# A change to a kernel

A Trainium2 kernel in raw Bass. Each change is traced through the code before it is run; then its result is given, and at the end why.

## The inputs

From the reference program:

~~~python
D_MODEL = 1024
BATCH = 1
SEQ = 512
DEPTH = 2
GDN_HEADS = 4
GDN_DK = 128
GDN_DV = 128
GDN_CONV = 4
GDN_CHUNK = 64
RWKV_HEADS = 8
RWKV_N = 64
RWKV_DECAY_LORA = 64
RWKV_AAA_LORA = 64
RWKV_GATE_LORA = 128
RWKV_LN_EPS = 64e-5
NSA_HEADS = 16
NSA_GROUPS = 2
NSA_HD = 64
CMP_LEN = 32
CMP_STRIDE = 16
CMP_HIDDEN = 256
SEL_BLOCK = 64
SEL_TOPN = 16
WINDOW = 512
NSA_QBLOCK = 64
ROPE_THETA = 500000.0
ROPE_DIM = NSA_HD // 4
D_FF = 4 * D_MODEL
NORM_EPS = 1e-6
GDN_QK_W = GDN_HEADS * GDN_DK
GDN_V_W = GDN_HEADS * GDN_DV
GDN_CONV_W = 2 * GDN_QK_W + GDN_V_W
GDN_W = GDN_CONV_W + GDN_V_W + 2 * GDN_HEADS
RWKV_W = RWKV_HEADS * RWKV_N
RWKV_IN_W = 3 * RWKV_W + RWKV_DECAY_LORA + RWKV_AAA_LORA + RWKV_GATE_LORA
AB_IN_W = GDN_W + RWKV_IN_W
AB_OUT_W = GDN_V_W + RWKV_W
NSA_KV_W = NSA_GROUPS * NSA_HD
NSA_IN_W = NSA_HEADS * NSA_HD + 6 * NSA_KV_W + 3 * NSA_HEADS
NSA_OUT_W = NSA_HEADS * NSA_HD
N_EVEN = (DEPTH + 1) // 2
N_ODD = DEPTH // 2
~~~

The reference program's inputs, by name, type and shape:

~~~text
x: float32 [1, 512, 1024]
positions: int32 [1, 512]
norm_mix_pre: float32 [2, 1024]
norm_mix_post: float32 [2, 1024]
norm_ffn_pre: float32 [2, 1024]
norm_ffn_post: float32 [2, 1024]
w_ffn_up: float32 [2, 1024, 4096]
w_ffn_down: float32 [2, 4096, 1024]
ab_w_in: float32 [1, 1024, 3848]
ab_w_out: float32 [1, 1024, 1024]
gdn_conv: float32 [1, 4, 1536]
gdn_a_log: float32 [1, 4]
gdn_dt_bias: float32 [1, 4]
gdn_norm: float32 [1, 128]
rwkv_mu: float32 [1, 1792]
rwkv_w0: float32 [1, 512]
rwkv_w2: float32 [1, 64, 512]
rwkv_a0: float32 [1, 512]
rwkv_a2: float32 [1, 64, 512]
rwkv_g2: float32 [1, 128, 512]
rwkv_k_k: float32 [1, 512]
rwkv_k_a: float32 [1, 512]
rwkv_r_k: float32 [1, 8, 64]
rwkv_ln_w: float32 [1, 512]
rwkv_ln_b: float32 [1, 512]
nsa_w_in: float32 [1, 1024, 1840]
nsa_w_out: float32 [1, 1024, 1024]
nsa_pe_k: float32 [1, 32, 64]
nsa_w1_k: float32 [1, 2048, 256]
nsa_w2_k: float32 [1, 256, 64]
nsa_pe_v: float32 [1, 32, 64]
nsa_w1_v: float32 [1, 2048, 256]
nsa_w2_v: float32 [1, 256, 64]
~~~

## The kernel

This version passes the check below. Parts that the changes do not touch are left out, as marked.

~~~python
from contextlib import ExitStack
import numpy as np
import concourse.bass as bass
from concourse import mybir
F32 = mybir.dt.float32
F32R = mybir.dt.float32r
I32 = mybir.dt.int32
ALU = mybir.AluOpType
ACT = mybir.ActivationFunctionType
AX = mybir.AxisListType
P = 128
T = 512
NT = T // P
D = 1024
KD = D // P
FF = 4096
NF = FF // P
RING = 4
GH, RH = 4, 8
RP = RH // 2
PAD = 4
# ... lines 22 to 29 left out
N_IN0 = 31
C_OUT0 = 32
# ... lines 32 to 46 left out
C_OFF, C_N = columns(CONST_PARTS)
# ... lines 48 to 55 left out
        lo, hi = C_OFF[name]
# ... lines 57 to 82 left out
        self.e, self.sem, self.base, self.n = eng, sem, 0, 0
    def link(self, ins):
        ins.then_inc(self.sem, 1)
        self.n += 1
        self.e.wait_ge(self.sem, self.base + self.n)
    def sig(self, ins, sem, value):
        ins.then_inc(sem, 1)
        self.e.wait_ge(sem, value)
# ... lines 91 to 98 left out
def program(nc, wstream, x, pos, params, consts, rows, out):
    with ExitStack() as ctx:
        sems = {}
        def sem(name):
            if name not in sems:
                sems[name] = ctx.enter_context(nc.semaphore(name))
            return sems[name]
        def sb(name, shape, dt=F32, c=ctx):
            return c.enter_context(nc.sbuf_tensor(name, shape, dt))
        bank = [ctx.enter_context(nc.psum_tensor(f"bank{i}", [P, 512], F32)) for i in range(8)]
        ring = sb("ring", [P, RING, D])
        con = sb("con", [P, C_N])
        par = sb("par", [P, P_N])
        xres = sb("xres", [P, NT, D])
        early = ExitStack()
        nrh = sb("nrh", [8, T], F32R, c=early)
        nrl = sb("nrl", [8, T], F32R, c=early)
        early.close()
        rowbuf = sb("rowbuf", [P, D])
        spare = sb("spare", [P, 1])
        spare_act = sb("spare_act", [P, 1])
# ... lines 120 to 122 left out
        def PR(name):
            return par[:, P_OFF[name][0]:P_OFF[name][1]]
        ident, ones, incl, bones = C("ident"), C("ones"), C("incl"), C("bones")
        eps = C("eps")[:, 0:1]
        ln_eps = C("eps")[:, 1:2]
        x_d = x.rearrange("(i p) d -> p i d", p=P)
        out_d = out.rearrange("(i p) d -> p i d", p=P)
        def dense(c, tag):
            return [sb(f"{n}{tag}", [P, k, w], F32R, c=c) for n, k, w in
# ... lines 132 to 147 stand in the diff
        l0p = ExitStack()
        D0 = dense(l0p, "0")
        baT = sb("baT", [2 * GH, T], c=l0p)
# ... lines 151 to 184 stand in the diff
        mh = ExitStack()
        hh = sb("hh", [P, HF, T], F32R, c=mh)
        hl = sb("hl", [P, HF, T], F32R, c=mh)
        mh.close()
        wh_o, wl_o = (sb(n, [P, RING, D], F32R, c=ml) for n in ("wh_o", "wl_o"))
        sb("rest", [P, 2 * HF * T - 2 * RING * D], c=ml)
# ... lines 191 to 201 stand in the diff
            eng.wait_ge(sem("stage_done"), 4 * n)
# ... lines 203 to 210 left out
        def stream(sp):
# ... lines 212 to 217 left out
            sp.dma_start(par[:, 0:P_EARLY], params[:, 0:P_EARLY]).then_inc(sem("par_early"), 16)
            load(2)
            sp.dma_start(par[:, P_EARLY:], params[:, P_EARLY:]).then_inc(sem("par_loaded"), 16)
            sp.dma_start(con[:, C_EARLY:], consts[:, C_EARLY:]).then_inc(sem("con_loaded"), 16)
            load(3)
            first = C_OUT0 // RING - 1
            def refill(it, c, base):
                sp.wait_ge(sem("w_lo"), it * RING + (base + c + 1))
                sp.dma_start(slot(c), wstream[bass.ds(it * RING + (base + RING + c), 1)].rearrange("a p d -> (a p) d")).then_inc(slot_sems[c], 16)
# ... lines 227 to 233 stand in the diff
        def split_hi(a, dn, c, it=0, per=0, reused=True):
            a.e.wait_ge(slot_sems[c % RING], it * (16 * per // RING) + 16 * (c // RING + 1))
            if reused:
                a.e.wait_ge(sem("w_used"), it * per + c + 1)
            a.sig(a.e.activation(dn[2][:, c % RING, :], slot(c), ACT.Copy), sem("w_hi"), it * per + c + 1)
        def used(eng, c, it=0, per=0):
            eng.wait_ge(sem("w_used"), it * per + (c + 1 + RING))
        def split_lo(v, dn, c, it=0, per=0):
            v.e.wait_ge(sem("w_hi"), it * per + c + 1)
            v.sig(v.e.tensor_tensor(dn[3][:, c % RING, :], slot(c), dn[2][:, c % RING, :].bitcast(F32), ALU.subtract), sem("w_lo"), it * per + c + 1)
# ... lines 244 to 255 left out
                ins.then_inc(sem("turned"), 1)
        def turned(dn, i, h):
            v = (slice(None), slice(4 * h, 4 * h + 4), slice(i * P, (i + 1) * P))
            return dn[0][v], dn[1][v], bank[2 * i + h][:, :].rearrange("p (k t) -> p k t", k=4)
        def norm_act(a, dn, ut):
            def high(i):
                a.e.wait_ge(sem("turned"), i + 1)
                for h in range(2):
                    hi, _, src = turned(dn, i, h)
                    a.sig(a.e.activation(hi, src, ACT.Copy), sem("high_done"), 2 * i + h + 1)
            for i in range(NT):
                if i >= 2:
                    a.e.wait_ge(sem("turned"), i - 1)
# ... lines 269 to 274 left out
        def norm_dve(v, dn, ut, row):
            def low(i):
                for h in range(2):
                    hi, lo, src = turned(dn, i, h)
                    v.e.wait_ge(sem("high_done"), 2 * i + h + 1)
# ... lines 280 to 289 left out
        def pre_in(act, c, row):
            act.dma_start(row[:, :], rows[5 + c:6 + c, :].to_broadcast([P, D])).then_inc(sem("pre_loaded"), 16)
        def row_in(act, r):
            act.dma_start(rowbuf[:, :], rows[r:r + 1, :].to_broadcast([P, D])).then_inc(sem("row_loaded"), 16)
# ... lines 294 to 359 left out
        Z_BANK = (3, 0, 1, 2)
# ... lines 361 to 373 left out
                    ins.then_inc(sem("turned"), 1)
# ... lines 375 to 383 left out
                    e.wait_ge(sem("turned"), 2 * i + h + 1)
                    e.activation(hi, src, ACT.Copy).then_inc(sem("high_done"), 1)
# ... lines 386 to 408 left out
                    e.wait_ge(sem("high_done"), 2 * i + h + 1)
# ... lines 410 to 446 left out
            def squares(j):
                pe.wait_ge(sem("sq_done"), j + 1)
                window = C("rows2")[:, 15 - 2 * j:23 - 2 * j] if j < 4 else C("row")[:, 19 - j:27 - j]
                pe.matmul(bank[6 if j < 4 else 7][0:8, :], window, sq[:, j % 2, :], start=(j in (0, 4)), stop=(j in (3, 11))).then_inc(sem("ss_ready"), 1)
            def spread_norm(j):
                if j in (0, 4):
                    pe.wait_ge(sem("inv_norm"), 1 if j == 0 else 2)
                if j == 0:
                    pe.wait_ge(sem("by_pool"), 1)
# ... lines 456 to 458 left out
                    pe.wait_ge(sem("normed"), j - 1)
                elif j == 4:
                    pe.wait_ge(sem("normed"), 4)
                    pe.wait_ge(sem("bonus_sb"), 1)
                elif j >= 8:
                    pe.wait_ge(sem("normed"), j - 3)
# ... lines 465 to 467 left out
            def bonuses():
                pe.wait_ge(sem("rk_done"), 4)
                for i in range(NT):
                    for b in range(4):
                        ins = pe.matmul(bank[4][:, i * RH + 2 * b:i * RH + 2 * b + 2], rk[:, b, i * P:(i + 1) * P], bones[:, 0:P:64],
                                        start=True, stop=True)
                ins.then_inc(sem("bonus_ready"), 1)
# ... lines 475 to 518 left out
        def proj0_dve(v):
# ... lines 520 to 563 left out
                e.wait_ge(sem("sq_done"), b + 1)
# ... lines 565 to 569 left out
                e.wait_ge(sem("root"), n)
                e.reciprocal(nr[:, :], nr[:, :]).then_inc(sem("nr_done"), 1)
            def inverse_lo(n):
                e.wait_ge(sem("nr_hi"), n)
                e.tensor_tensor(nrl[:, :], nr[:, :], nrh[:, :].bitcast(F32), ALU.subtract).then_inc(sem("inv_norm"), 1)
# ... lines 575 to 578 left out
                    v.sig(e.tensor_tensor(kkT[:, j, :], kkT[:, j, :], n, ALU.mult), sem("normed"), j + 1)
                    e.scalar_tensor_tensor(aT[:, j, :], kkT[:, j, :], -1.0, aT[:, j, :], ALU.mult, ALU.mult)
                elif j < 8:
                    e.scalar_tensor_tensor(F(j - 4), F(j - 4), float(P) ** -0.5, n, ALU.mult, ALU.mult).then_inc(sem("normed"), 1)
                else:
                    e.tensor_tensor(F(j - 4), F(j - 4), n, ALU.mult).then_inc(sem("normed"), 1)
# ... lines 585 to 619 left out
            for c in range(NTB + 2, N_IN0):
                split_lo(v, D0, c)
                if c == NTB + 2:
# ... lines 623 to 631 stand in the diff
            e.tensor_copy(spread[:, 4:12, :], ident[:, 0:8].unsqueeze(2).to_broadcast([P, 8, P])).then_inc(sem("by_pool"), 1)
            for j, p in enumerate(MIXED):
# ... lines 634 to 636 left out
                    e.wait_ge(sem("shifted"), j - 1)
# ... lines 638 to 643 stand in the diff
                e.activation(sq[:, j % 2, :], src, ACT.Square).then_inc(sem("sq_done"), 1)
# ... lines 645 to 648 left out
            def a_gate():
                for b in range(4):
                    e.wait_ge(sem("a_ready"), b + 1)
                    e.activation(aT[:, b, :], bank[4 + b][:, :], ACT.Sigmoid, bias=PR("a0")[:, b:b + 1]).then_inc(sem("a_done"), 1)
# ... lines 653 to 668 left out
            def root(n):
                e.wait_ge(sem("ss_ready"), 4 if n == 1 else 12)
                if n == 2:
                    e.wait_ge(sem("inv_norm"), 1)
                e.activation(nr[:, :], bank[6 if n == 1 else 7][0:8, :], ACT.Sqrt, bias=eps[0:8]).then_inc(sem("root"), 1)
            def root_hi(n):
                e.wait_ge(sem("nr_done"), n)
                if n == 2:
                    e.wait_ge(sem("spread"), 4)
                e.activation(nrh[:, :], nr[:, :], ACT.Copy).then_inc(sem("nr_hi"), 1)
# ... lines 679 to 681 left out
            for p in range(NTB):
# ... lines 683 to 710 left out
                if SLOT[p] is None:
                    e.activation(baT[:, :], bank[p % 4][0:8, :], ACT.Copy).then_inc(sem("fT_in"), 1)
                else:
# ... lines 714 to 722 stand in the diff
            return slice(n * P, (n + 1) * P)
        def b4(i):
            return bank[i][:, :].rearrange("p (h c) -> p h c", h=4)
# ... lines 726 to 741 left out
        def event(n, lv, gr):
# ... lines 743 to 750 stand in the diff
                    e.wait_ge(sem("gbc_ready"), n)
                e.tensor_copy(gB[:, :, :], gs[:, n, 0, :].unsqueeze(2).to_broadcast([P, GH, P])).then_inc(sem("gB_in"), 1)
# ... lines 753 to 756 left out
            def level_a(n, lv):
                for part, (lo, hi) in enumerate(((0, 2), (2, 3), (3, 6))):
                    if lv == 1 and part == 0:
                        e.wait_ge(sem("qk_masked"), 2 * n + 2)
                    elif lv == 1:
                        e.wait_ge(sem("sc_sb"), RH * n + (2 if part == 1 else RH))
                    if lv > 2 or n:
                        e.wait_ge(sem("x_ready"), event(n, lv - 2, part // 2))
                    src = Ds[:, n % 2] if part == 0 else SC[n % 2][:, 2 * lo - 4:2 * hi - 4, 0:P]
                    dst = Ac[:, lv % 2, lo:hi, :].rearrange("p a c -> p (a c)")
                    e.tensor_copy(as_half(dst, lv), half_of(src, lv, 1)).then_inc(sem("ac_in"), 1)
            gates(0)
            decays(0)
            for k in range(NT):
# ... lines 771 to 782 stand in the diff
                    ins = pe.transpose(bank[dst][:, q * P:(q + 1) * P], src(q), ident)
                ins.then_inc(sem("pre_turned"), 1)
            def gates(n):
                pe.wait_ge(sem("gB_in"), n + 1)
                if n:
                    pe.wait_ge(sem("vrt_sb"), n)
# ... lines 789 to 817 left out
            def scores(n, p):
# ... lines 819 to 821 left out
                if p < 2:
# ... lines 823 to 828 stand in the diff
                        lhs = aT[r, p, tok(n)] if a == 0 else fT[r, KRB + p, tcol(n)]
# ... lines 830 to 833 left out
            def turn_nb(n):
                pe.wait_ge(sem("sc_sb"), RH * n + 7)
# ... lines 836 to 866 left out
                        pe.wait_ge(sem("o_done" if g else "s_done"), n)
# ... lines 868 to 879 left out
            def turn_t(n):
                for g in range(3):
                    pe.wait_ge(sem("t_sb"), even(n, LEVELS - 1, min(g, 1)))
# ... lines 883 to 888 stand in the diff
                pe.wait_ge(sem("vrt_sb"), min(m + 2, NT))
# ... lines 890 to 918 left out
                if not last:
                    for h in range(GH):
                        ins = pe.matmul(bank[3][:, h * P:(h + 1) * P], lws[:, m, h * P:(h + 1) * P], VN[:, h, :], start=True, stop=True)
# ... lines 922 to 927 stand in the diff
                pe.wait_ge(sem("ub_sb"), m + 1)
                if m:
                    for p in range(RP):
# ... lines 931 to 936 left out
                ins.then_inc(sem("yr_ready"), 1)
                if not last:
                    for h in range(RH):
                        p, r = h // 2, slice(64 * (h % 2), 64 * (h % 2) + 64)
                        dst = bank[6][r, 64 * p:64 * p + 64]
# ... lines 942 to 947 stand in the diff
# ... lines 948 to 955 left out
            for k in range(NT):
# ... lines 957 to 961 left out
                if ahead:
# ... lines 963 to 968 stand in the diff
# ... lines 969 to 975 left out
# ... lines 976 to 981 stand in the diff
# ... lines 982 to 992 left out
# ... lines 993 to 1000 stand in the diff
                    e.wait_ge(sem("cum_ready"), 2 * n + c + 1)
                    e.activation(exq[:, 2 * c:2 * c + 2, :], two, ACT.Exp)
                    e.activation(exn[:, 2 * c:2 * c + 2, :], two[:, :, P:2 * P], ACT.Exp, scale=-1.0)
# ... lines 1004 to 1024 left out
                e.activation(fT[:, VRB:VRB + 4, tcol(n)], b4(6), ACT.Copy).then_inc(sem("vrt_sb"), 1)
            def level_u(n, lv):
                for g in range(2):
                    e.wait_ge(sem("t_sb"), even(n, lv - 1, g))
                    src = half_of(trio(Ti, g).rearrange("p a b c -> p (a b) c"), lv, 1)
                    e.activation(as_half(trio(Tc, g).rearrange("p a c -> p (a c)"), lv), src, ACT.Copy).then_inc(sem("tc_sb"), 1)
                for g in range(2):
                    e.wait_ge(sem("u_turned"), event(n, lv, g))
                    e.activation(trio(U, g), b4(3 + g)[:, 0:3, :], ACT.Copy).then_inc(sem("u_sb"), 1)
# ... lines 1034 to 1058 left out
            for k in range(NT):
# ... lines 1060 to 1066 left out
                level_u(k, 2)
# ... lines 1068 to 1083 stand in the diff
            same = C("same").rearrange("p (l c) -> p l c", l=LEVELS - 1)
# ... lines 1085 to 1113 left out
            def level_x(n, lv):
                for g in range(2):
                    e.wait_ge(sem("x_ready"), event(n, lv, g))
                    m = same[:, lv - 1, :].unsqueeze(1).to_broadcast([P, 3, 64])
                    e.tensor_tensor(trio(Xb, g), bank[g][:, 0:192].rearrange("p (a c) -> p a c", a=3), m, ALU.mult).then_inc(sem("x_sb"), 1)
            def level_t(n, lv):
                for g in range(2):
                    e.wait_ge(sem("y_ready"), event(n, lv, g))
                    for q in range(2):
# ... lines 1123 to 1128 stand in the diff
                    vt = fT[:, VB + h, tcol(m)]
                    ins = e.scalar_tensor_tensor(vt, b4(3)[:, h, :], gcol(m, 2, h), vt, ALU.mult, ALU.add)
                ins.then_inc(sem("vv_done"), 1)
            def recur(m):
                last = m == NT - 1
# ... lines 1134 to 1143 left out
                if m:
                    e.wait_ge(sem("o1_sb"), m)
                    e.tensor_tensor(o, b4(4), o, ALU.subtract).then_inc(sem("o_done"), 1)
# ... lines 1147 to 1153 stand in the diff
                    e.wait_ge(sem("p_ready"), m + 1)
# ... lines 1155 to 1171 left out
            for k in range(NT):
# ... lines 1173 to 1184 left out
                if ahead:
# ... lines 1186 to 1191 stand in the diff
                level_t(k, 3)
                if ahead:
                    scores(k + 1, 0)
                level_x(k, 4)
# ... lines 1196 to 1310 stand in the diff
            ins.then_inc(sem("tile_done"), 1)
            for k in range(KD):
# ... lines 1313 to 1320 left out
        def o_ready(eng, first, n, i, h):
            if i < NT - 1 or h == 0:
                eng.wait_ge(sem("tile_done"), 7 * (n // 2) + i + 1)
            else:
# ... lines 1325 to 1336 stand in the diff
                    post_half(a, i, h, bank[2 * i + h][:, :], "o_sq", 4 * n + 2 * i + h + 1)
# ... lines 1338 to 1352 left out
            ahead_hi(a, first + KD + 3, first + 3)
# ... lines 1354 to 1361 stand in the diff
            e.wait_ge(sem("pre_loaded"), 16 * (n + 2))
            def scaled(i, h):
                return ffo[:, i, half(h)]
            def scale(i):
# ... lines 1366 to 1656 left out
            a.e.dma_start(posi[:, :], pos).then_inc(sem("aux_loaded"), 16)
# ... lines 1658 to 1663 left out
            e.wait_ge(sem("aux_loaded"), 48)
# ... lines 1665 to 1683 left out
        def prep_pool(g):
            for kv in range(2):
                for gr in range(KG):
                    src = f1[:, :, KC + kv * KVW + gr * HD:KC + kv * KVW + (gr + 1) * HD].unsqueeze(2).to_broadcast([P, NT, 2, HD])
                    g.sig(g.e.tensor_copy(dup[:, kv, gr], src), sem("dup_done"), 2 * kv + gr + 1)
            g.sig(g.e.memset(X2[:, :, :, T - 1:], 0.0), sem("zeroed"), 1)
# ... lines 1690 to 1925 left out
        def att_pool(g):
            e = g.e
            e.memset(yat[:, :, :], 0.0)
            e.memset(vx[:, :, :, :, HD:], 1.0)
            for b, v0 in enumerate((VS, VW)):
                ins = e.tensor_copy(vx[:, :, b, :, 0:HD], f1[:, :, v0:v0 + KVW].rearrange("p k (g d) -> p k g d", d=HD))
            ins.then_inc(sem("v_in"), 1)
# ... lines 1933 to 1988 left out
        def att_act(a):
            e = a.e
            def exps(g, i):
                w = (i + 1) * P
                e.wait_ge(sem("s_max"), NT * g + max(i, 1) + 1)
                e.activation(pb[:, i, 0:w], s_of(i), ACT.Exp, bias=nmax[:, g % 2, i:i + 1]).then_inc(sem("p_sb"), 1)
            for i in range(NT):
                exps(0, i)
            for g in range(NG):
                cmp_act(a, g)
                turned_out(e, g, 1)
                turned_out(e, g, 2)
                for i in range(NT):
                    if i == 2:
                        turned_out(e, g, 3)
                    if g + 1 < NG:
                        exps(g + 1, i)
# ... lines 2006 to 2036 left out
        def yturn_pe(pe):
            for i in range(NT):
                for k in range(KD):
                    ins = pe.transpose(bank[2 * i + k // 4][:, (k % 4) * P:(k % 4 + 1) * P], yat[:, i, k * P:(k + 1) * P], ident)
                ins.then_inc(sem("turned"), 1)
        def yturn_act(a):
            for i in range(NT):
                a.e.wait_ge(sem("turned"), 12 + i + 1)
                for h in range(2):
                    hi, _, src = turned(DM, i, h)
                    a.sig(a.e.activation(hi, src, ACT.Copy), sem("high_done"), 16 + 2 * i + h + 1)
        def yturn_dve(v):
            for i in range(NT):
                for h in range(2):
                    v.e.wait_ge(sem("high_done"), 16 + 2 * i + h + 1)
                    hi, lo, src = turned(DM, i, h)
                    v.link(v.e.tensor_tensor(lo, src, hi.bitcast(F32), ALU.subtract))
        block = ctx.enter_context(nc.Block())
        @block.sync
        def _(sp):
            stream(sp)
        @block.gpsimd
        def _(pool):
# ... lines 2060 to 2062 left out
            meet(pool, 1)
            proj0_pool(g)
# ... lines 2065 to 2078 stand in the diff
            pe.wait_ge(sem("con_early"), 16)
            norm_pe0(pe)
# ... lines 2081 to 2100 stand in the diff
        def _(act):
# ... lines 2102 to 2105 left out
            meet(act, 1)
# ... lines 2107 to 2127 stand in the diff
            for i in range(NT):
                act.wait_ge(sem("x_new"), 24 + 2 * i + 2)
                act.dma_start(out_d[:, i, :], xres[:, i, :]).then_inc(sem("x_moved"), 16)
            act.wait_ge(sem("x_moved"), 16 * NT)
        @block.vector
        def _(dve):
            v = Chain(dve, sem("dve_chain"))
            norm_dve0(v)
            meet(dve, 1)
# ... lines 2137 to 2155 stand in the diff
    k, n = w.shape[0] // P, w.shape[1] // cols
# ... lines 2157 to 2199 left out
    rows = _np.stack([w["norm_mix_post"][0], w["norm_ffn_post"][0], w["norm_mix_post"][1], w["norm_ffn_post"][1],
                      _np.concatenate([w["rwkv_ln_w"][0], w["rwkv_ln_b"][0]]),
                      w["norm_mix_pre"][0], w["norm_ffn_pre"][0], w["norm_mix_pre"][1], w["norm_ffn_pre"][1]])
# ... lines 2203 to 2215 left out
~~~

## The check

Each version is built for the chip and then run in the instruction-level simulator with its race detector on. The run must end, and the outputs must be finite and agree with the reference within bounds. A version can fail by a data race, a semaphore race, a deadlock, NaN or inf, wrong values, a read of memory that it has not written, or a refusal by the build. The simulator fills memory that was never written with NaN and refuses most reads of bytes that still belong to an earlier tile.

## Change 1, to the kernel above

~~~diff
--- before.py
+++ after.py
@@ -132,16 +132,17 @@
                     (("uh", KD, T), ("ul", KD, T), ("wh", RING, D), ("wl", RING, D))]
         l0 = ExitStack()
         fT = sb("fT", [P, 26, PAD + T], c=l0)
+        gst = sb("gst", [P, 4, 16], c=l0)
+        gs = sb("gs", [P, NT, 7, GH], c=l0)
+        bonus = sb("bonus", [P, NT, RH], c=l0)
+        hst = sb("hst", [P, 5, NT, RH], c=l0)
         early = ExitStack()
         spread = sb("spread", [P, 12, P], F32R, c=early)
         nr = sb("nr", [8, T], c=early)
         early.close()
         z = sb("z", [P, NT, 512], c=l0)
         lws = sb("lws", [P, NT, 512], c=l0)
-        gst = sb("gst", [P, 4, 16], c=l0)
-        gs = sb("gs", [P, NT, 7, GH], c=l0)
         QB, KB, VB, RB, KRB, VRB, WA, GD = 0, 4, 8, 12, 16, 20, 24, 25
-        bonus = sb("bonus", [P, NT, RH], c=l0)
         kkT = sb("kkT", [P, 4, T], c=l0)
         aT = sb("aT", [P, 4, T], c=l0)
         sq0 = kkT[:, :, :].rearrange("p (a b) t -> p a (b t)", a=2)
@@ -151,34 +152,27 @@
         tmpc = sb("tmpc", [P, 2, T], c=l0p)
         l0p.close()
         l0t = ExitStack()
+        Ti = sb("Ti", [P, 6, 2, P], c=l0t)
         exq = sb("exq", [P, RP, 2 * P], c=l0t)
-        exn = sb("exn", [P, RP, P], c=l0t)
         est = sb("est", [P, NT, 2, RP], c=l0t)
         e12 = sb("e12", [P, RP], c=l0t)
         RA = sb("RA", [P, 2, RP, 2, P], c=l0t)
-        Xb = sb("Xb", [P, 6, 64], c=l0t)
-        U = sb("U", [P, 6, P], c=l0t)
-        Ti = sb("Ti", [P, 6, 2, P], c=l0t)
         TT = sb("TT", [P, 12, P], c=l0t)
-        gB = sb("gB", [P, GH, P], c=l0t)
         Dn = sb("Dn", [P, 2, GH, P], c=l0t)
-        Ds = sb("Ds", [P, 2, GH, P], c=l0t)
         S = sb("S", [P, GH, P], c=l0t)
         Sr = sb("Sr", [P, RP, P], c=l0t)
         VN = sb("VN", [P, GH, P], c=l0t)
         Wb = sb("Wb", [P, 512], c=l0t)
         Ub = sb("Ub", [P, 512], c=l0t)
+        exn = sb("exn", [P, RP, P], c=l0t)
+        Xb = sb("Xb", [P, 6, 64], c=l0t)
+        U = sb("U", [P, 6, P], c=l0t)
+        gB = sb("gB", [P, GH, P], c=l0t)
+        Ds = sb("Ds", [P, 2, GH, P], c=l0t)
         Ac = sb("Ac", [P, 2, 6, P], c=l0t)
         Tc = sb("Tc", [P, 6, P], c=l0t)
-        SC = [x[:, :, :].rearrange("p a (b c) -> p (a b) c", b=2) for x in (xres, ring)]
+        SC = [x[:, :, :].rearrange("p a (b c) -> p (a b) c", b=2) for x in (ring, xres)]
         l0t.close()
-        l0m = ExitStack()
-        o_n = sb("o_n", [P, NT, 512], c=l0m)
-        y_n = sb("y_n", [P, NT, 512], c=l0m)
-        t1 = sb("t1", [P, NT, 512], c=l0m)
-        t2 = kkT
-        hst = sb("hst", [P, 8, NT, RH], c=l0m)
-        l0m.close()
         l0.close()
         ml = ExitStack()
         HF = NF // 2
@@ -191,11 +185,12 @@
         wh_m, wl_m = (sb(n, [P, RING, D], F32R, c=ml) for n in ("wh_m", "wl_m"))
         ffo = sb("ffo", [P, NT, D], c=ml)
         prerow = sb("prerow", [P, D], c=ml)
+        hraw = sb("hraw", [P, 2, T], c=ml)
+        sb("apart", [P, 1120], c=ml)
         uh_m, ul_m = (sb(n, [P, KD, T], F32R, c=ml) for n in ("uh_m", "ul_m"))
         DM = [uh_m, ul_m, wh_m, wl_m]
         DO = [uh_m, ul_m, wh_o, wl_o]
         DD = [uh_m, ul_m] + [x[:, :, :].rearrange("p (a b) t -> p a (b t)", a=RING) for x in (uh_m, ul_m)]
-        hraw = sb("hraw", [P, 2, T], c=ml)
         ml.close()
         def meet(eng, n):
             eng.drain().then_inc(sem("stage_done"), 1)
@@ -227,7 +222,7 @@
             for c in range(RING, C_OUT0):
                 sp.wait_ge(sem("w_lo"), c - RING + 1)
                 sp.dma_start(slot(c), wstream[stored(c)]).then_inc(slot_sems[c % RING], 16)
-            sp.wait_ge(sem("yr_ready"), NT)
+            sp.wait_ge(sem("yr_ready"), NT - 1)
             with sp.Fori(0, N_CHUNK // RING - 1 - first) as it:
                 for c in range(RING):
                     refill(it, c, first * RING)
@@ -623,9 +618,6 @@
                     shift(NTB - 1)
                 for j in range(4):
                     normed(4 + 4 * (c - NTB - 2) + j)
-            used(v.e, N_IN0)
-            for i in range(0, NT, 2):
-                e.tensor_copy(z[:, i, :], bank[Z_BANK[i]][:, :])
         def proj0_pool(g):
             e = g.e
             e.tensor_copy(spread[:, 0:4, :].rearrange("p b (h c) -> p (b h) c", h=2), ident[:, 0:8].unsqueeze(2).to_broadcast([P, 8, 64]))
@@ -638,6 +630,7 @@
                 e.tensor_tensor(tmpd[:, j % 2, :], fT[:, b, PAD - 1:PAD - 1 + T], F(b), ALU.subtract).then_inc(sem("diff"), 1)
         def proj0_act(a):
             e = a.e
+            e.dma_start(rowbuf[:, :], rows[4:5, :].to_broadcast([P, D])).then_inc(sem("aux_loaded"), 16)
             def square(j, src):
                 if j >= 2:
                     e.wait_ge(sem("ss_ready"), j - 1)
@@ -714,9 +707,10 @@
                     e.activation(F(SLOT[p]), bank[p % 4][:, :], ACT.Copy).then_inc(sem("fT_in"), 1)
             for c in range(NTB + 2, N_IN0):
                 split_hi(a, D0, c)
+            e.activation(spare_act[:, :], eps, ACT.Silu)
             used(e, N_IN0)
-            for i in range(1, NT, 2):
-                e.activation(z[:, i, :], bank[Z_BANK[i]][:, :], ACT.Copy)
+            for i in range(NT):
+                e.activation(z[:, i, :], bank[Z_BANK[i]][:, :], ACT.Silu)
         def tcol(n):
             return slice(PAD + n * P, PAD + (n + 1) * P)
         def tok(n):
@@ -743,8 +737,39 @@
             return X_PER * n + 2 * (lv - 1) + gr + 1
         def trio(x, gr):
             return x[:, 3 * gr:3 * gr + 3]
+        def heads8(x):
+            return x.rearrange("p b (c d) -> p b c d", c=2)
+        def o_of(m):
+            return fT[:, QB:QB + 4, tcol(m)]
+        def y_of(m):
+            return fT[:, RB:RB + 4, tcol(m)]
+        def b_of(m):
+            return fT[:, KRB:KRB + 4, tcol(m)]
+        def o_squares(m):
+            return fT[:, KB:KB + 4, tcol(m)]
+        def y_squares(m):
+            return fT[:, VB:VB + 4, tcol(m)]
+        def per_head(k, m):
+            return hst[:, k, m, :].rearrange("p (b c) -> p b c", c=2).unsqueeze(3).to_broadcast([P, 4, 2, 64])
         def chunk_pool(g):
             e = g.e
+            def bonuses(m):
+                if m < NT - 1:
+                    e.wait_ge(sem("p_ready"), m + 1)
+                else:
+                    e.wait_ge(sem("vrt_sb"), NT)
+                if m == 0:
+                    e.wait_ge(sem("aux_loaded"), 16)
+                w = bonus[:, m, :].rearrange("p (b c) -> p b c", c=2).unsqueeze(3).to_broadcast([P, 4, 2, 64])
+                g.link(e.tensor_tensor(heads8(b_of(m)), heads8(fT[:, VRB:VRB + 4, tcol(m)]), w, ALU.mult))
+                g.sig(e.tensor_tensor(b_of(m), b_of(m), rowbuf[:, 512:1024].rearrange("p (b c) -> p b c", b=4), ALU.add), sem("by_pool"), 1 + m + 1)
+            def gated(m):
+                e.wait_ge(sem("o_done"), m + 1)
+                e.wait_ge(sem("sq_done"), 12 + 2 * m + 1)
+                g.link(e.tensor_tensor(o_of(m), o_of(m), z[:, m, :].rearrange("p (b c) -> p b c", b=4), ALU.mult))
+            def scaled_o(m):
+                e.wait_ge(sem("inv_norm"), 3 + m // 3)
+                g.sig(e.tensor_tensor(o_of(m), o_of(m), hst[:, 1, m, 0:GH].unsqueeze(2).to_broadcast([P, GH, P]), ALU.mult), sem("by_pool"), 5 + m + 1)
             e.memset(Sr[:, :, :], 0.0).then_inc(sem("state_init"), 1)
             def gates(n):
                 if n:
@@ -771,12 +796,24 @@
                 ahead = k + 1 < NT
                 if ahead:
                     gates(k + 1)
-                for lv in (1, 2, 3):
-                    level_a(k, lv)
+                level_a(k, 1)
+                level_a(k, 2)
+                if k:
+                    bonuses(k - 1)
+                level_a(k, 3)
                 if ahead:
                     decays(k + 1)
-                for lv in (4, 5, 6):
-                    level_a(k, lv)
+                else:
+                    bonuses(k)
+                level_a(k, 4)
+                level_a(k, 5)
+                level_a(k, 6)
+                if k:
+                    gated(k - 1)
+            for m in range(NT - 1):
+                scaled_o(m)
+            gated(NT - 1)
+            scaled_o(NT - 1)
         def chunk_pe(pe):
             def turn(dst, src):
                 for q in range(4):
@@ -823,6 +860,8 @@
                     pe.wait_ge(sem("qk_masked"), 2 * n + p + 1)
                 if p >= 2:
                     pe.wait_ge(sem("sc_sb"), RH * n + 2 * (p - 1))
+                if p == 1 and n >= 2:
+                    pe.wait_ge(sem("normed"), 12 + n - 1)
                 for a, src in enumerate((aT, fT)):
                     for h in (2 * p, 2 * p + 1):
                         r = slice(64 * (h % 2), 64 * (h % 2) + 64)
@@ -883,6 +922,19 @@
                     for q in range(4):
                         ins = pe.transpose(bank[g][:, q * P:(q + 1) * P], Ti[:, 2 * g + q // 2, q % 2, :], ident)
                     ins.then_inc(sem("tt_turned"), 1)
+            def gate_product(m):
+                if m == NT - 1:
+                    pe.wait_ge(sem("normed"), 12 + m)
+                pe.matmul(bank[2][:, :], fT[:, GD, tcol(m)], PR("g2"), start=True, stop=True).then_inc(sem("g_ready"), 1)
+            def turn_o(m):
+                pe.wait_ge(sem("m_sb"), m + 1)
+                pe.wait_ge(sem("by_pool"), 5 + m + 1)
+                if m == 2:
+                    pe.wait_ge(sem("o_low"), 1)
+                for x, b in ((o_of(m), OB[m]), (y_of(m), OB[m] + 1)):
+                    for q in range(4):
+                        ins = pe.transpose(bank[b][:, q * P:(q + 1) * P], x[:, q, :], ident)
+                ins.then_inc(sem("turned"), 1)
             def recur(m):
                 last = m == NT - 1
                 hv = lambda x, p, h: x[:, VRB + p, PAD + m * P + 64 * (h % 2):PAD + m * P + 64 * (h % 2) + 64]
@@ -922,6 +974,8 @@
                     ins.then_inc(sem("s_ready"), 1)
                 if m:
                     pe.wait_ge(sem("o1_sb"), m)
+                if last:
+                    turn_o(0)
                 for h in range(GH):
                     ins = pe.matmul(bank[4][:, h * P:(h + 1) * P], Dn[:, m % 2, h, :], VN[:, h, :], start=True, stop=True)
                 ins.then_inc(sem("o2_ready"), 1)
@@ -942,6 +996,9 @@
                         pe.matmul(dst, aT[:, p, m * P + r.start:m * P + r.stop], Ub[:, 64 * h:64 * h + 64], start=True, stop=False)
                         ins = pe.matmul(dst, fT[:, KRB + p, PAD + m * P + r.start:PAD + m * P + r.stop], hv(fT, p, h), start=False, stop=True)
                     ins.then_inc(sem("p_ready"), 1)
+                if last:
+                    turn_o(1)
+                    turn_o(2)
             pe.wait_ge(sem("state_init"), 1)
             gates(0)
             cumulate(0)
@@ -963,6 +1020,8 @@
                     gates(k + 1)
                     cumulate(k + 1)
                 level_y(k, 1)
+                if k:
+                    gate_product(k - 1)
                 if ahead:
                     turn_v(k + 1)
                     turn_k(k + 1)
@@ -976,6 +1035,8 @@
                 level_y(k, 3)
                 if ahead:
                     scores(k + 1, 1)
+                else:
+                    gate_product(k)
                 level_x(k, 4)
                 if ahead:
                     scores(k + 1, 2)
@@ -993,8 +1054,33 @@
                 level_y(k, 6)
                 turn_t(k)
             recur(NT - 1)
+            return turn_o
+        OB = (0, 2, 0, 6)
+        def high_o(a, m):
+            a.e.wait_ge(sem("turned"), 8 + m + 1)
+            for h in range(2):
+                hi, _, src = turned_o(m, h)
+                a.sig(a.e.activation(hi, src, ACT.Copy, scale=PR("gnorm") if h == 0 else 1.0), sem("high_done"), 8 + 2 * m + h + 1)
+        def low_o(v, m):
+            for h in range(2):
+                v.e.wait_ge(sem("high_done"), 8 + 2 * m + h + 1)
+                hi, lo, src = turned_o(m, h)
+                ins = v.e.scalar_tensor_tensor(lo, src, PR("gnorm") if h == 0 else 1.0, hi.bitcast(F32), ALU.mult, ALU.subtract)
+                v.link(ins) if h == 0 else v.sig(ins, sem("o_low"), m + 1)
+        def turned_o(m, h):
+            w = (slice(None), slice(4 * h, 4 * h + 4), tok(m))
+            return DM[0][w], DM[1][w], b4(OB[m] + h)
         def chunk_act(a):
             e = a.e
+            def squares(m):
+                e.wait_ge(sem("o_done"), m + 1)
+                a.sig(e.activation(o_squares(m), o_of(m), ACT.Square), sem("sq_done"), 12 + 2 * m + 1)
+                e.wait_ge(sem("y_done"), m + 1)
+                a.sig(e.activation(y_squares(m), y_of(m), ACT.Square), sem("sq_done"), 12 + 2 * m + 2)
+            def roots(n, tiles):
+                e.wait_ge(sem("ss_sb"), n)
+                a.link(e.activation(hst[:, 0, tiles, 0:GH], hst[:, 0, tiles, 0:GH], ACT.Sqrt, bias=eps, scale=1.0 / P))
+                a.sig(e.activation(hst[:, 3, tiles, :], hst[:, 3, tiles, :], ACT.Sqrt, bias=ln_eps, scale=1.0 / 64), sem("root"), 2 + n)
             def exps(n):
                 for c in range(2):
                     two = bank[5 + c][:, :].rearrange("p (b t) -> p b t", b=2)
@@ -1068,16 +1154,39 @@
                 if ahead:
                     values(k + 1)
                     keys(k + 1)
-                for lv in (3, 4, 5):
-                    level_u(k, lv)
+                level_u(k, 3)
+                if k:
+                    squares(k - 1)
+                level_u(k, 4)
+                level_u(k, 5)
                 if ahead:
                     turned_nb(k + 1)
                     turned_kt(k + 1)
                 level_u(k, 6)
                 if ahead:
                     turned_vr(k + 1)
+                else:
+                    roots(1, slice(0, 3))
                 turned_t(k)
             recur(NT - 1)
+            def split_o(k):
+                split_hi(a, [None, None] + list(o_weights(C_OUT0 + k, C_OUT0)), C_OUT0 + k, reused=False)
+            split_o(0)
+            high_o(a, 0)
+            split_o(1)
+            high_o(a, 1)
+            squares(NT - 1)
+            e.dma_start(xres[:, :, :], x_d).then_inc(sem("aux_loaded"), 16)
+            pre_in(e, 1, prerow)
+            high_o(a, 2)
+            roots(2, slice(3, 4))
+            split_o(2)
+            split_o(3)
+            e.wait_ge(sem("normed"), 12 + NT)
+            row_in(e, 0)
+            high_o(a, 3)
+            for k in range(4, KD):
+                split_o(k)
         def chunk_dve(v):
             e = v.e
             tri = con[:, C_OFF["strict"][0]:C_OFF["incl"][1]].unsqueeze(1).to_broadcast([P, 2, 2 * P])
@@ -1123,6 +1232,27 @@
                         t = half_of(trio(Ti, g)[:, :, q, :], lv, 0)
                         ins = e.tensor_tensor(t, as_half3(bank[3 * q + g][:, 0:192], lv), t, ALU.add)
                     ins.then_inc(sem("t_sb"), 1)
+            A = fT[:, WA, PAD:].rearrange("p (b c) -> p b c", b=4)
+            def gate_parts(m):
+                e.wait_ge(sem("g_ready"), m + 1)
+                e.wait_ge(sem("by_pool"), 1 + m + 1)
+                v.link(e.tensor_tensor(A, b4(2), rowbuf[:, 0:512].rearrange("p (b c) -> p b c", b=4), ALU.mult))
+                v.sig(e.tensor_tensor(b_of(m), b4(2), b_of(m), ALU.mult), sem("normed"), 12 + m + 1)
+            def square_sums(m):
+                e.wait_ge(sem("sq_done"), 12 + 2 * m + 1)
+                v.link(e.tensor_reduce(hst[:, 0, m, 0:GH], o_squares(m), AX.X, ALU.add))
+                e.wait_ge(sem("sq_done"), 12 + 2 * m + 2)
+                ins = e.tensor_reduce(hst[:, 3, m, :].rearrange("p (b c) -> p b c", c=2), heads8(y_squares(m)), AX.X, ALU.add)
+                v.sig(ins, sem("ss_sb"), m - 1) if m >= 2 else v.link(ins)
+            def weighted(m):
+                v.link(e.tensor_tensor(y_of(m), y_of(m), A, ALU.mult))
+            def inverses(n, tiles):
+                e.wait_ge(sem("root"), 2 + n)
+                v.link(e.reciprocal(hst[:, 1, tiles, 0:GH], hst[:, 0, tiles, 0:GH]))
+                v.sig(e.reciprocal(hst[:, 4, tiles, :], hst[:, 3, tiles, :]), sem("inv_norm"), 2 + n)
+            def finished(m):
+                v.link(e.tensor_tensor(heads8(y_of(m)), heads8(y_of(m)), per_head(4, m), ALU.mult))
+                v.sig(e.tensor_tensor(y_of(m), y_of(m), b_of(m), ALU.add), sem("m_sb"), m + 1)
             def corrected(m):
                 e.wait_ge(sem("ks_ready"), m)
                 for h in range(GH):
@@ -1147,7 +1277,9 @@
                 else:
                     e.tensor_copy(o, b4(4)).then_inc(sem("o_done"), 1)
                 e.wait_ge(sem("yr_ready"), m + 1)
-                e.tensor_copy(fT[:, RB:RB + 4, tcol(m)], b4(5)).then_inc(sem("y_done"), 1)
+                y = heads8(b4(5))
+                v.link(e.tensor_reduce(hst[:, 2, m, :].rearrange("p (b c) -> p b c", c=2), y, AX.X, ALU.add))
+                e.scalar_tensor_tensor(heads8(y_of(m)), per_head(2, m), -1.0 / 64, y, ALU.mult, ALU.add).then_inc(sem("y_done"), 1)
                 if not last:
                     e.wait_ge(sem("cum_read"), 2 * m + 4)
                     v.link(e.tensor_tensor(e12[:, :], est[:, m, 1, :], est[:, m + 1, 0, :], ALU.mult))
@@ -1186,6 +1318,8 @@
                     scaled(k + 1)
                 level_x(k, 2)
                 level_t(k, 2)
+                if k:
+                    gate_parts(k - 1)
                 level_x(k, 3)
                 if ahead:
                     products(k + 1)
@@ -1196,115 +1330,63 @@
                 if ahead:
                     scores(k + 1, 1)
                 level_t(k, 4)
+                if k:
+                    square_sums(k - 1)
                 if ahead:
                     scores(k + 1, 2)
                 level_x(k, 5)
+                if k:
+                    weighted(k - 1)
                 if ahead:
                     scores(k + 1, 3)
+                else:
+                    gate_parts(k)
                 level_t(k, 5)
                 level_x(k, 6)
                 level_t(k, 6)
+            inverses(1, slice(0, 3))
             corrected(NT - 1)
+            for m in range(NT - 1):
+                finished(m)
             recur(NT - 1)
-        def tile4(x, i):
-            return x[:, i, :].rearrange("p (b c) -> p b c", b=4)
-        def o_of(i):
-            return fT[:, QB:QB + 4, PAD + i * P:PAD + (i + 1) * P]
-        def v_of(i):
-            return fT[:, VRB:VRB + 4, PAD + i * P:PAD + (i + 1) * P]
-        def out0_pool(g):
-            e = g.e
-            e.wait_ge(sem("aux_loaded"), 16)
-            for i in range(NT):
-                vt = v_of(i)
-                w = bonus[:, i, :].rearrange("p (b c) -> p b c", c=2).unsqueeze(3).to_broadcast([P, 4, 2, 64])
-                vh = vt.rearrange("p b (c d) -> p b c d", c=2)
-                g.link(e.tensor_tensor(vh, vh, w, ALU.mult))
-                g.sig(e.tensor_tensor(vt, vt, rowbuf[:, 512:1024].rearrange("p (b c) -> p b c", b=4), ALU.add), sem("by_pool"), 1 + i + 1)
-            e.wait_ge(sem("inv_norm"), 3)
-            e.wait_ge(sem("z_silu"), 1)
-            for i in range(NT):
-                g.link(e.tensor_tensor(tile4(o_n, i), o_of(i), hst[:, 1, i, 0:GH].unsqueeze(2).to_broadcast([P, GH, P]), ALU.mult))
-                g.sig(e.tensor_tensor(o_n[:, i, :], o_n[:, i, :], z[:, i, :], ALU.mult), sem("by_pool"), 5 + i + 1)
-        def out0_act(a):
-            e = a.e
-            e.dma_start(rowbuf[:, :], rows[4:5, :].to_broadcast([P, D])).then_inc(sem("aux_loaded"), 16)
-            for i in range(NT):
-                e.activation(tile4(t2, i), o_of(i), ACT.Square).then_inc(sem("sq_done"), 1)
-            a.link(e.activation(z[:, :, :], z[:, :, :], ACT.Silu))
-            e.sem_inc(sem("z_silu"), 1)
-            for i in range(NT):
-                e.wait_ge(sem("normed"), 12 + i + 1)
-                e.activation(t1[:, i, :], y_n[:, i, :], ACT.Square).then_inc(sem("sq_done"), 1)
-            e.wait_ge(sem("ss_sb"), 1)
-            a.link(e.activation(hst[:, 0, :, 0:GH], hst[:, 0, :, 0:GH], ACT.Sqrt, bias=eps, scale=1.0 / P))
-            a.sig(e.activation(hst[:, 3, :, :], hst[:, 3, :, :], ACT.Sqrt, bias=ln_eps, scale=1.0 / 64), sem("root"), 3)
-            for i in range(NT):
-                e.wait_ge(sem("turned"), 8 + i + 1)
-                for h in range(2):
-                    hi, _, src = turned(DM, i, h)
-                    a.sig(e.activation(hi, src, ACT.Copy, scale=PR("gnorm") if h == 0 else 1.0), sem("high_done"), 8 + 2 * i + h + 1)
-        def out0_dve(v):
-            e = v.e
-            hd = lambda x: x.rearrange("p b (c d) -> p b c d", c=2)
-            h8 = lambda k, i: hst[:, k, i, :].rearrange("p (b c) -> p b c", c=2)
-            w3 = lambda x: x.unsqueeze(3).to_broadcast([P, 4, 2, 64])
-            for i in range(NT):
-                y = fT[:, RB:RB + 4, PAD + i * P:PAD + (i + 1) * P]
-                v.link(e.tensor_reduce(h8(2, i), hd(y), AX.X, ALU.add))
-                v.link(e.tensor_scalar(h8(2, i), h8(2, i), 1.0 / 64, None, ALU.mult))
-                v.sig(e.tensor_tensor(hd(tile4(y_n, i)), hd(y), w3(h8(2, i)), ALU.subtract), sem("normed"), 12 + i + 1)
-                e.wait_ge(sem("sq_done"), 12 + i + 1)
-                v.link(e.tensor_reduce(hst[:, 0, i, 0:GH], tile4(t2, i), AX.X, ALU.add))
-            for i in range(NT):
-                e.wait_ge(sem("sq_done"), 16 + i + 1)
-                ins = e.tensor_reduce(h8(3, i), hd(tile4(t1, i)), AX.X, ALU.add)
-                v.link(ins) if i < NT - 1 else v.sig(ins, sem("ss_sb"), 1)
-            e.wait_ge(sem("root"), 3)
-            v.sig(e.reciprocal(hst[:, 1, :, 0:GH], hst[:, 0, :, 0:GH]), sem("inv_norm"), 3)
-            v.link(e.reciprocal(hst[:, 4, :, :], hst[:, 3, :, :]))
-            e.wait_ge(sem("aux_loaded"), 16)
-            e.wait_ge(sem("g_ready"), 1)
-            for i in range(NT):
-                yn = tile4(y_n, i)
-                v.link(e.tensor_tensor(hd(yn), hd(yn), w3(h8(4, i)), ALU.mult))
-                v.link(e.tensor_tensor(y_n[:, i, :], y_n[:, i, :], rowbuf[:, 0:512], ALU.mult))
-                e.wait_ge(sem("by_pool"), 1 + i + 1)
-                v.link(e.tensor_tensor(yn, yn, v_of(i), ALU.add))
-                v.sig(e.tensor_tensor(y_n[:, i, :], bank[4 + i][:, :], y_n[:, i, :], ALU.mult), sem("m_sb"), i + 1)
-            for i in range(NT):
-                for h in range(2):
-                    e.wait_ge(sem("high_done"), 8 + 2 * i + h + 1)
-                    hi, lo, src = turned(DM, i, h)
-                    v.link(e.scalar_tensor_tensor(lo, src, PR("gnorm") if h == 0 else 1.0, hi.bitcast(F32), ALU.mult, ALU.subtract))
-        def out0_pe(pe):
-            for i in range(NT):
-                ins = pe.matmul(bank[4 + i][:, :], fT[:, GD, PAD + i * P:PAD + (i + 1) * P], PR("g2"), start=True, stop=True)
-            ins.then_inc(sem("g_ready"), 1)
-            for i in range(NT):
-                pe.wait_ge(sem("m_sb"), i + 1)
-                pe.wait_ge(sem("by_pool"), 5 + i + 1)
-                for q in range(4):
-                    pe.transpose(bank[2 * i][:, q * P:(q + 1) * P], o_n[:, i, q * P:(q + 1) * P], ident)
-                for q in range(4):
-                    ins = pe.transpose(bank[2 * i + 1][:, q * P:(q + 1) * P], y_n[:, i, q * P:(q + 1) * P], ident)
-                ins.then_inc(sem("turned"), 1)
+            def split_o(k):
+                split_lo(v, [None, None] + list(o_weights(C_OUT0 + k, C_OUT0)), C_OUT0 + k)
+            split_o(0)
+            low_o(v, 0)
+            low_o(v, 1)
+            split_o(1)
+            square_sums(NT - 1)
+            weighted(NT - 1)
+            low_o(v, 2)
+            inverses(2, slice(3, 4))
+            finished(NT - 1)
+            split_o(2)
+            split_o(3)
+            low_o(v, 3)
+            for k in range(4, KD):
+                split_o(k)
         def o_weights(c, first):
             return DM[2:] if c - first < RING else DO[2:]
-        def oproj_pe(pe, first, n):
+        def oproj_pe(pe, first, n, turn_o=None):
             mh, ml_ = DM[:2]
+            if n == 0:
+                pe.wait_ge(sem("o_low"), 3)
             def product(i, h, k):
                 c = first + k
                 wh, wl = o_weights(c, first)
                 t = slice(i * P, (i + 1) * P)
                 return mm3(pe, bank[2 * i + h][:, :], mh[:, k, t], ml_[:, k, t], wh[:, c % RING, half(h)], wl[:, c % RING, half(h)], k == 0, k == KD - 1)
             for k in range(KD):
+                if n == 0 and k == 4:
+                    turn_o(3)
                 weights(pe, first + k)
                 for i in range(2):
                     for h in range(2):
                         ins = product(i, h, k)
                     if k == KD - 1:
                         ins.then_inc(sem("tile_done"), 1)
+            if n == 0:
+                pe.wait_ge(sem("o_low"), 4)
             for h in range(2):
                 for k in range(KD):
                     ins = product(2, h, k)
@@ -1325,12 +1407,11 @@
                 used(eng, first + KD - 1)
         def oproj_act(a, n, first):
             e = a.e
-            if n == 0:
-                e.dma_start(xres[:, :, :], x_d).then_inc(sem("aux_loaded"), 16)
-            row_in(e, n)
-            pre_in(e, n + 1, prerow)
-            for k in range(KD):
-                split_hi(a, [None, None] + list(o_weights(first + k, first)), first + k, reused=False)
+            if n:
+                row_in(e, n)
+                pre_in(e, n + 1, prerow)
+                for k in range(KD):
+                    split_hi(a, [None, None] + list(o_weights(first + k, first)), first + k, reused=False)
             def post(i):
                 for h in range(2):
                     o_ready(e, first, n, i, h)
@@ -1354,8 +1435,9 @@
             high_out(a, DM, n, 3)
         def oproj_dve(v, n, first):
             e = v.e
-            for k in range(KD):
-                split_lo(v, [None, None] + list(o_weights(first + k, first)), first + k)
+            if n:
+                for k in range(KD):
+                    split_lo(v, [None, None] + list(o_weights(first + k, first)), first + k)
             if n == 0:
                 e.wait_ge(sem("aux_loaded"), 32)
             e.wait_ge(sem("row_loaded"), 16 * (n + 1))
@@ -2065,14 +2147,11 @@
             meet(pool, 2)
             chunk_pool(g)
             meet(pool, 3)
-            out0_pool(g)
+            prep_pool(g)
             meet(pool, 4)
+            att_pool(g)
             meet(pool, 5)
-            prep_pool(g)
             meet(pool, 6)
-            att_pool(g)
-            meet(pool, 7)
-            meet(pool, 8)
         @block.tensor
         def _(pe):
             pe.sem_inc(sem("w_used"), RING)
@@ -2081,20 +2160,17 @@
             meet(pe, 1)
             proj0_pe(pe)
             meet(pe, 2)
-            chunk_pe(pe)
-            meet(pe, 3)
-            out0_pe(pe)
-            meet(pe, 4)
-            oproj_pe(pe, C_OUT0, 0)
+            turn_o = chunk_pe(pe)
+            oproj_pe(pe, C_OUT0, 0, turn_o)
             mlp_pe(pe, C_MLP0, 0)
             proj1_pe(pe)
+            meet(pe, 3)
+            prep_pe(pe)
+            meet(pe, 4)
+            att_pe(pe)
             meet(pe, 5)
-            prep_pe(pe)
+            yturn_pe(pe)
             meet(pe, 6)
-            att_pe(pe)
-            meet(pe, 7)
-            yturn_pe(pe)
-            meet(pe, 8)
             oproj_pe(pe, C_OUT1, 2)
             mlp_pe(pe, C_MLP1, 1)
         @block.scalar
@@ -2107,21 +2183,18 @@
             proj0_act(a)
             meet(act, 2)
             chunk_act(a)
-            meet(act, 3)
-            out0_act(a)
-            meet(act, 4)
             oproj_act(a, 0, C_OUT0)
             row_in(act, 1)
             pre_in(act, 2, prerow)
             mlp_act(a, C_MLP0, 0)
             proj1_act(a)
+            meet(act, 3)
+            prep_act(a)
+            meet(act, 4)
+            att_act(a)
             meet(act, 5)
-            prep_act(a)
+            yturn_act(a)
             meet(act, 6)
-            att_act(a)
-            meet(act, 7)
-            yturn_act(a)
-            meet(act, 8)
             oproj_act(a, 2, C_OUT1)
             row_in(act, 3)
             mlp_act(a, C_MLP1, 1)
@@ -2137,19 +2210,16 @@
             proj0_dve(v)
             meet(dve, 2)
             chunk_dve(v)
-            meet(dve, 3)
-            out0_dve(v)
-            meet(dve, 4)
             oproj_dve(v, 0, C_OUT0)
             mlp_dve(v, C_MLP0, 0)
             proj1_dve(v)
+            meet(dve, 3)
+            prep_dve(v)
+            meet(dve, 4)
+            att_dve(v)
             meet(dve, 5)
-            prep_dve(v)
+            yturn_dve(v)
             meet(dve, 6)
-            att_dve(v)
-            meet(dve, 7)
-            yturn_dve(v)
-            meet(dve, 8)
             oproj_dve(v, 2, C_OUT1)
             mlp_dve(v, C_MLP1, 1)
 def chunks_of(w, cols, kper):
~~~

### Trace

1. The diff, hunk by hunk.
 - `gst`, `gs`, `bonus` move ahead of `spread`/`nr`; `hst` shrinks to [P,5,NT,RH] and moves into `l0`.
 - `l0t` is reordered; `SC` becomes `(ring, xres)`; `o_n`, `y_n`, `t1` go; `hraw` moves and a pad `apart` is added.
 - `stream` waits `yr_ready` NT-1 instead of NT.
 - `proj0_dve` loses its `z` copies; `proj0_act` writes all of `z` with Silu, and gains a DMA into `rowbuf` as its first line.
 - `chunk_pool`, `chunk_pe`, `chunk_act`, `chunk_dve` take over the `out0_*` work (semaphores `by_pool`, `sq_done`, `normed`, `ss_sb`, `root`, `inv_norm`, `m_sb`, `turned`, `high_done`, new `o_low`).
 - `oproj_*` drop their n == 0 preamble; two stages go, and `meet` numbers are shifted.

2. `meet` numbers. Printed bodies: pool, PE, ACT and DVE all call 2, 3, 4, 5, 6 in order, with 1 before. `eng.wait_ge(sem("stage_done"), 4 * n)` needs four arrivals per stage, and all four engines supply them. This closes.

3. `z` over `spread` and `nr`. `spread` is 12·128·4 = 6144 bytes, `nr` 512·4 = 2048, together 8192; `z` is 4·512·4 = 8192 and starts where `spread` started. Could the Silu writes hit live bytes? `used(e, N_IN0)` waits for `w_used` 31+1+4 = 36, the PE being past chunk 31, and the PE's `spread_norm` waits `inv_norm` 2, after `inverse_lo(2)` has read `nr`. The last readers precede the write.

4. The same idiom stands earlier: `early = ExitStack()`, `nrh` and `nrl` as [8, T] F32R, `early.close()`, then `rowbuf = sb("rowbuf", [P, D])`. In bytes per partition: `nrh` 2048, `nrl` 2048, sum 4096; `rowbuf` 1024·4 = 4096. The closed stack hands the space back, so `rowbuf[:, 0:512]` is `nrh` and `rowbuf[:, 512:1024]` is `nrl` on partitions 0 to 7. Who uses them now in the same stage?
 - New first line of `proj0_act`: `e.dma_start(rowbuf[:, :], rows[4:5, :]...).then_inc(sem("aux_loaded"), 16)`. It writes all 128 partitions.
 - Still in `proj0_act`: `root_hi(n)` does `e.activation(nrh[:, :], nr[:, :], ACT.Copy)`, for n = 1 and 2.
 - Still in `proj0_dve`: `inverse_lo(n)` writes `nrl`.
 - The PE reads both for the norm spread; `root_hi(2)` waits `spread` 4 for those reads.
 In the version before, the DMA was in `out0_act`, after `meet(act, 3)`, well past the last use of `nrh`.

5. Is there a wait between the DMA and `root_hi(1)`? `root_hi` waits `nr_done`, whose chain is `ss_ready` 4, `root`, `nr_done`: squares, matmuls and a reciprocal, none depending on `aux_loaded`. `inverse_lo` waits `nr_hi` only. The printed wait on `aux_loaded` for this transfer is the pool's `if m == 0: e.wait_ge(sem("aux_loaded"), 16)` in `bonuses(0)`, one stage later. Issuing the DMA from ACT's own queue gives no completion order: the Trainium skill's DMA page says that the ordering a kernel author has is the completion semaphore's full count. So the DMA's write and ACT's write of `nrh`, and DVE's write of `nrl`, share bytes with nothing ordering them.

6. What if the DMA lands first in time? Then `root_hi` and `inverse_lo` replace the group-norm weight and bias on partitions 0 to 7. `gate_parts` multiplies by `rowbuf[:, 0:512]` and `bonuses` adds `rowbuf[:, 512:1024]`, so tokens 0 to 7 of each 128-token tile take inverse norms and their low parts in place of weights. No later DMA reloads row 4 before those reads. Values would be wrong even without a race report; the race is met earlier, in stage 2.

7. `SC` swap. Tile 0 and 2 now use `ring`, tiles 1 and 3 `xres`. `refill` waits `yr_ready` 3, given by `recur(2)` on the PE, the last product of tile 2. Tile 3's scores are in `xres`, whose reload by `e.dma_start(xres[:, :, :], x_d)` comes after `high_o(a, 1)`, which needs `turned` 10, from `turn_o(1)`, after the PE's `yr_ready` increment of tile 3. Ordered.

8. Semaphore counts. `by_pool`: 1 from `proj0_pool`, then `bonuses` 0..3 give 2..5, `scaled_o` 0..3 give 6..9; pool order is bonuses 0, 1, 2, 3, then scaled 0, 1, 2, gated 3, scaled 3. `sq_done` runs 13..20 and `normed` 13..16. `ss_sb` takes 1 at m = 2 and 2 at m = 3; `root` 3 and 4; `inv_norm` 3 and 4, and `3 + m // 3` gives 3, 3, 3, 4. `high_done` 8+2m+h+1 gives 9..16. All are monotone with a single incrementing engine at a time.

9. Could the tail deadlock? PE `turn_o(0)` in `recur(3)` waits `m_sb` 1 and `by_pool` 6. `m_sb` 1 comes from `finished(0)`, placed before DVE's `recur(3)`, and needs `inverses(1)`, from `roots(1)`, fed by `square_sums(2)`. `by_pool` 6 needs `gated(2)`: `o_done` 3, `sq_done` 17, both given during tile 3. No cycle appears. `turn_o(2)` waits `o_low` 1, from `low_o(0)`, which needs DVE past `recur(3)`; the PE has issued `yr_ready` by then. `turn_o(3)` at k == 4 waits work that DVE issues after `split_o(1)`. Closed.

10. Aliasing of `uh_m`. In `ml`: 65536 + 32768 + 16384 + 4096 + 4096 + 4480 = 127360. If nothing unseen lies between `aT` and `l0t`, `l0t` starts near 87904 and `Ub` ends near 126960, so `uh_m` lies over `exn`, `Xb`, `U` and later tensors, which die by tile 3's `level_u`/`turned_t`. The layout appears intended; the omitted lines decide the rest.

11. Weighing. The tail machinery is ordered where printed. The DMA moved into `proj0_act` overlaps `nrh` and `nrl` in time and bytes, and no printed wait orders it. The race on `rowbuf` bytes comes first on every schedule; the corrupted weights would follow only if no race were reported. The forecast is a data race.

Verdict before the run: it fails with a data race (chance of passing: 6 in 100).

### Result

The version failed with a data race.

~~~text
RaceCondition: Single-core race (core 0)
WRITE(nrh) without proper synchronization with prior op WRITE(rowbuf) that updates aux_loaded to 16, but this WRITE only waited on aux_loaded >= 0. The prior op is SDMA packets on HWDGE queue of Activation (qActDynamicHW) engines 0,1,2,3,4,5,6,7,8,9,10,11,12,13,14,15 (#2 on engine 0).
Prior Instruction I-10001 : ACT DMACopy wait:S[stage_done]>=4 out=[dt.float32@rowbuf_set:[[1024, 128], [1, 1024]]] in=[dt.float32@in_rows_dram_set+4096:[[0, 128], [1, 1024]]] queue=qActDynamicHW mode=Copy oob_is_err=True cce_op=AluOpType.bypass single_packet=False ant_dge_precooked=True  update:S[aux_loaded]+=16
Current Instruction I-10133 : ACT Activation wait:S[nr_done]>=1 out=[dt.float32r@nrh_set:[[512, 8], [1, 512]]] in=[dt.float32@nr_set:[[512, 8], [1, 512]], 0, 1, 0] func=ActivationFunctionType.Copy  update:S[nr_hi]++1
~~~

## Trying a fix

Steps 4 and 5 found this: I-10001 is the `rowbuf` load, I-10133 is `root_hi(1)` writing `nrh` after `nr_done` 1, with no `aux_loaded` wait. The load must follow every `nrh`/`nrl` use; the start of `chunk_act`, behind `meet(act, 2)`, supplies that.

~~~diff
--- before.py
+++ after.py
@@ -631,5 +631,4 @@
         def proj0_act(a):
             e = a.e
-            e.dma_start(rowbuf[:, :], rows[4:5, :].to_broadcast([P, D])).then_inc(sem("aux_loaded"), 16)
             def square(j, src):
                 if j >= 2:
@@ -1073,4 +1072,5 @@
         def chunk_act(a):
             e = a.e
+            e.dma_start(rowbuf[:, :], rows[4:5, :].to_broadcast([P, D])).then_inc(sem("aux_loaded"), 16)
             def squares(m):
                 e.wait_ge(sem("o_done"), m + 1)
~~~

`meet(act, 2)` puts the load after all engines' use of `nrh` and `nrl`. The pool still waits for `aux_loaded` 16 before reading `rowbuf`, and `by_pool` carries that order to `gate_parts`. Counts and space stay the same, since the `xres` load still makes 32. The risk is a second fault in the merged tail that the early race hid; the printed waits and byte totals close there, so passing is likely. Chance of passing: 82 in 100.

The patched version passed the check.

The run confirms that with the load at the head of `chunk_act` the race is gone, no second fault shows in the simulator and the values agree; the patched version was not run on a chip. The patch cures the fault. It gives up only the overlap of this load with `proj0`. Directly after `used(e, N_IN0)` in `proj0_act` would likely do too, but that rests on left-out lines of `proj0_pe`.

## Why change 1 failed

Rule: two accesses to the same bytes, at least one of them a write, need an order between them. The message names two writes that have none, and the Trainium skill's DMA page says the completion semaphore is the ordering an author has. Before the change, the place of the load in `out0_act`, after `meet(act, 3)`, kept it behind every use of `nrh` and `nrl`.

A chip could be harmed too (not run). If the DMA lands first, `root_hi` and `inverse_lo` overwrite the row on partitions 0 to 7, which `gate_parts` and `bonuses` later read. If it lands during use, it spoils the inverse norms.

The trace in hindsight. Steps 4 and 5 decided it: shared bytes, then no wait on the load before `root_hi(1)`.

Two steps are false in a detail. Step 1 says that `oproj_*` drop their n == 0 preamble; `oproj_act` and `oproj_dve` skip their weight splits for n == 0, but `oproj_pe` drops nothing and gains `n == 0` waits and `turn_o(3)`. Step 7 calls the `yr_ready` increment of `recur(2)` "the last product of tile 2"; under `if not last` the `p_ready` products come after it. They read `aT`, `Ub` and `fT`, not `ring`, so its ordering stands.

The recounted numbers hold: 127360, 87904, 126960, and the semaphore values of step 8. The condition under 87904 holds too: the lines from `aT` to `l0t` are all printed, and what `l0p` allocates between them is closed again.

Steps 3, 9 and 10 rest partly on left-out lines (the order in `proj0_pe`, where `recur(2)` is called, the last uses of the tensors under `uh_m`). The patched version's pass settles those doubts for the simulator only. Step 6's second fault, the overwritten row, is also gone there.

To carry over. When a load is moved to an earlier stage, check which buffers share the destination's bytes through a closed allocation stack, and whether each use of those buffers is ordered, by a stage meeting or a wait, either before the load or after the last read of what it brings.
